# A change to a kernel

A Trainium2 kernel in Tile. Each change is traced through the code before it is run; then its result is given, and at the end why.

## The inputs

From the reference program:

~~~python
D_MODEL = 4096
BATCH = 1
SEQ = 256
DEPTH = 1
D_MIX = D_MODEL
D_POOL = D_MIX // 4
D_ATTN = D_MIX // 2
D_SSM = D_MIX - D_POOL - D_ATTN
POOL_WINDOWS = (2, 4, 8, 16)
N_POOL_GROUPS = len(POOL_WINDOWS)
POOL_GROUP = D_POOL // N_POOL_GROUPS
HEAD_DIM = 128
N_HEADS = D_ATTN // HEAD_DIM
Q_BLOCK = 128
SSM_GROUP = 16
N_SSM_GROUPS = D_SSM // SSM_GROUP
SSM_STATE = 64
D_IN = 2 * D_POOL + 4 * D_ATTN + 2 * D_SSM
EPS = 1e-6
kernel_name = "hybrid_pool_stickbreak_s5_parallel"
_SPLIT_SIZES = (D_POOL, D_POOL, D_ATTN, D_ATTN, D_ATTN, D_ATTN, D_SSM, D_SSM)
_SPLIT_OFFSETS = tuple(int(v) for v in np.cumsum(_SPLIT_SIZES)[:-1])
_drawn_inputs = setup_inputs
def setup_inputs(seed: int = 0) -> dict:
    key = jax.random.key(seed)
    ks = jax.random.split(key, 20)
    f32 = jnp.float32
    nrm = lambda k, shape, s: jax.random.normal(k, shape, f32) * s
    n_idx = jnp.arange(SSM_STATE, dtype=f32)
    return {
        "x": jax.random.normal(ks[0], (BATCH, SEQ, D_MODEL), f32),
        "ln_g": 1.0 + nrm(ks[1], (DEPTH, D_MODEL), 0.02),
        "w_in": nrm(ks[2], (DEPTH, D_MODEL, D_IN), D_MODEL ** -0.5),
        "w_pool": nrm(ks[3], (DEPTH, N_POOL_GROUPS, POOL_GROUP, POOL_GROUP), POOL_GROUP ** -0.5),
        "pool_scale": 1.0 + nrm(ks[4], (DEPTH, D_POOL), 0.1),
        "lam_re": -0.5 + nrm(ks[5], (DEPTH, N_SSM_GROUPS, SSM_STATE), 0.01),
        "lam_im": math.pi * n_idx + nrm(ks[6], (DEPTH, N_SSM_GROUPS, SSM_STATE), 0.01),
        "log_dt": jax.random.uniform(ks[7], (DEPTH, N_SSM_GROUPS), f32,
                                     math.log(1e-3), math.log(1e-1)),
        "b_re": nrm(ks[8], (DEPTH, N_SSM_GROUPS, SSM_STATE, SSM_GROUP), (2 * SSM_GROUP) ** -0.5),
        "b_im": nrm(ks[9], (DEPTH, N_SSM_GROUPS, SSM_STATE, SSM_GROUP), (2 * SSM_GROUP) ** -0.5),
        "c_re": nrm(ks[10], (DEPTH, N_SSM_GROUPS, SSM_GROUP, SSM_STATE), (2 * SSM_STATE) ** -0.5),
        "c_im": nrm(ks[11], (DEPTH, N_SSM_GROUPS, SSM_GROUP, SSM_STATE), (2 * SSM_STATE) ** -0.5),
        "d_skip": nrm(ks[12], (DEPTH, D_SSM), 1.0),
        "w_glu": nrm(ks[13], (DEPTH, D_SSM, 2 * D_SSM), D_SSM ** -0.5),
        "b_glu": nrm(ks[14], (DEPTH, 2 * D_SSM), 0.01),
        "branch_g": 1.0 + nrm(ks[15], (DEPTH, D_MIX), 0.02),
        "w_out": nrm(ks[16], (DEPTH, D_MIX, D_MODEL), (2 * DEPTH * D_MIX) ** -0.5),
        "final_g": 1.0 + nrm(ks[17], (D_MODEL,), 0.02),
    }
def setup_inputs(seed=0):
    import zlib
    import numpy as np
    out = dict(_drawn_inputs(seed))
    spreads = {}
    factors = {'ln_g': 4.689,
     'pool_scale': 2.977,
     'lam_re': 64.0,
     'lam_im': 41.112,
     'log_dt': 41.944,
     'b_re': 57.328,
     'b_im': 57.784,
     'c_re': 58.176,
     'c_im': 58.624,
     'b_glu': 29.004,
     'branch_g': 20.529,
     'final_g': 8.168}
    for name, (base, spread) in spreads.items():
        noise = np.random.default_rng([zlib.crc32(name.encode()), seed]).standard_normal(out[name].shape)
        drawn = base * np.exp(spread * noise) if base else spread * noise
        out[name] = __import__('jax').numpy.asarray(drawn.astype(out[name].dtype))
    for name, factor in factors.items():
        out[name] = (out[name] * factor).astype(out[name].dtype)
    return out
~~~

## The kernel

This version passes the check below. Parts that the changes do not touch are left out, as marked.

~~~python
import math
from collections import deque
import numpy as np
import concourse.bacc as bacc
import concourse.bass as bass
import concourse.tile as tile
from concourse import mybir
from concourse.bass_utils import run_bass_kernel_spmd
F32 = mybir.dt.float32
F32R = mybir.dt.float32r
BF16 = mybir.dt.bfloat16
I32 = mybir.dt.int32
AF = mybir.ActivationFunctionType
ALU = mybir.AluOpType
PSUM = bass.MemoryType.PSUM
P = 128
L = 256
D = 4096
KT = D // P
NU = 512
EPS = 1e-6
QS = 128.0 ** -0.5
WINDOWS = (2, 4, 8, 16)
G0 = 2.0 * math.sqrt(2.0 / math.pi)
MAGIC = 12582912.0
LOAD_AHEAD = 4
SPLIT_AHEAD = 2
HELD = 4
SUMS_AHEAD = 1
SEVEN = (2, 5, 7, 9, 11)
SQUARE_AT = (0, 1, 3, 4, 6, 7, 9, 10)
SSM_FROM = 30
SSM_RATE = 1.5
POOL_X, POOL_G, Q0, K0, V0, A_G, S_U, S_G = 0, 1024, 2048, 4096, 6144, 8192, 10240, 11264
IN_ORDER = (
    [("su", S_U + 512 * i) for i in range(2)]
    + [("px", POOL_X + 512 * i) for i in range(2)]
    + [("pg", POOL_G + 512 * i) for i in range(2)]
    + [("sg", S_G + 512 * i) for i in range(2)]
    + [("v", V0), ("q", Q0), ("k", K0)]
    + [("v", V0 + 512), ("q", Q0 + 512), ("k", K0 + 512)]
    + [("v", V0 + 1024), ("q", Q0 + 1024), ("k", K0 + 1024)]
    + [("glu", n) for n in (1024, 0, 1536, 512)]
    + [("v", V0 + 1536), ("q", Q0 + 1536), ("k", K0 + 1536)]
    + [("ag", A_G + 512 * i) for i in range(4)]
)
OUT_KT = list(range(0, 8)) + list(range(24, 32)) + list(range(8, 24))
N_SUB = 24 * 16 + 4 * 4 + 8 * 16
def body(tc, a, out, ctx):
    nc = tc.nc
    V, S, T = nc.vector, nc.scalar, nc.tensor
    ctx.enter_context(tc.manual_schedule(engines={mybir.EngineType.SP}))
    def side_dma(dst, src):
        d = S.dma_start(dst, src)
        tc.add_manual_dep(
            d.ins, state["gate"],
            mybir.DependencyInfo(mybir.DependencyClass.NoSync, mybir.DependencyReason.DATA),
            reason="after the first loads",
        )
    S.preload_act_table_set("natural_log_exp_and_others")
    def pool(name, bufs=1, **kw):
        return ctx.enter_context(tc.tile_pool(name=name, bufs=bufs, **kw))
    cp = pool("const")
# ... lines 64 to 68 left out
    def tt(o, x, y, op):
        V.tensor_tensor(o, x, y, op)
    def ts(o, x, s1, op0, s2=None, op1=None):
        if s2 is None:
            V.tensor_scalar(o, x, s1, None, op0)
        else:
            V.tensor_scalar(o, x, s1, s2, op0, op1)
    def stt(o, x, s, y, op0, op1):
        V.scalar_tensor_tensor(o, x, s, y, op0, op1)
    def act(o, x, f, **kw):
        S.activation(o, x, f, **kw)
    ident = cp.tile([P, P], F32, name="ident")
    tneg = cp.tile([P, P], F32R, name="tneg")
    oneneg = cp.tile([P, P], F32R, name="oneneg")
    identb = cp.tile([P, P], BF16, name="identb")
    maskb = cp.tile([P, P], BF16, name="maskb")
    ones = cp.tile([P, P], F32, name="ones")
    prm = cp.tile([P, 72], F32, name="prm")
    rtok = cp.tile([P, 2], F32, name="rtok")
    rrow = cp.tile([P, L], F32, name="rrow")
    ln_g = prm[:, 0:32]
    branch_g = prm[:, 32:64]
    d_skip = prm[:, 64:72]
    xhl = xp.tile([P, KT, 2, L], F32R, name="xhl")
    def rsqrt_mean(dst, ss, n, mean_over, tp, tag):
        m = tp.tile([P, n], F32, tag=tag, bufs=3, name="rs_m")
        t = tp.tile([P, n], F32, tag=tag, bufs=3, name="rs_t")
        ts(m, ss, 1.0 / mean_over, ALU.mult, EPS, ALU.add)
        act(t, m, AF.Ln)
        act(dst, t, AF.Exp, scale=-0.5)
        tt(t, dst, m, ALU.mult)
        stt(t, t, -0.5, dst, ALU.mult, ALU.mult)
        stt(dst, t, 1.5, dst, ALU.add, ALU.mult)
    wtiles, htiles = {}, {}
    held = []
    def load_first():
        w = wp.tile([P, 2, NU], F32, tag="w", bufs=LOAD_AHEAD, name="w")
        xt = bp.tile([P, 2, L], F32, tag="k4", bufs=6, name="xt")
        for j in range(2):
            nc.sync.dma_start(w[:, j, :], a["ws"][0, :, j, :])
            if j == 0:
                nc.sync.dma_start(prm, a["prm"])
            nc.sync.dma_start(xt[:, j, :], a["xT"][0, :, j, :])
        wtiles[0], xtiles[0] = w, xt
    def load(i):
        w = wp.tile([P, 2, NU], F32, tag="w", bufs=LOAD_AHEAD, name="w")
        nc.sync.dma_start(w, a["ws"][i])
        wtiles[i] = w
    def hi_lo(dst_hi, dst_lo, src):
        act(dst_hi, src, AF.Copy)
        tt(dst_lo, src, dst_hi.bitcast(F32), ALU.subtract)
    def seven(i):
        return i < N_SUB and subs[i][1] in SEVEN and units[subs[i][0]][0] == "out"
    def sums_seven(i):
        w = wtiles[i]
        left, right = w[:, :, 0:L], w[:, :, L:2 * L]
        t = bp.tile([P, 4, L], F32, tag="k4", bufs=6, name="t7")
        tt(t[:, 0:2, :], right, w[:, 0, :].rearrange("p (c m) -> p c m", c=2), ALU.subtract)
        tt(t[:, 2, :], right[:, 1, :], t[:, 0, :], ALU.subtract)
        tt(t[:, 3, :], left[:, 1, :], t[:, 2, :], ALU.subtract)
        sums = bp.tile([P, 2, 4, L], F32R, tag="k8", bufs=3, name="sums7")
        hi_lo(sums[:, 0], sums[:, 1], t)
        htiles[i] = sums
    def split_seven(i):
        w = wtiles.pop(i)
        raw = []
        for kk in range(2):
            n = L if kk == 0 else NU
            hi = wp.tile([P, NU], F32R, tag="hi", bufs=5, name="hi")
            lo = wp.tile([P, NU], F32R, tag="lo", bufs=5, name="lo")
            hi_lo(hi[:, 0:n], lo[:, 0:n], w[:, kk, 0:n])
            raw.append((hi, lo))
        htiles[i] = (raw, htiles[i])
    def mm_seven(i, s, ps, pp):
        (b11, b2), sums = htiles.pop(i)
        xa, xb, y = xhl[:, 2 * s], xhl[:, 2 * s + 1], state["s7"][s]
        lo_half, hi_half = slice(0, P), slice(P, L)
        first = s == SEVEN[0]
        last = s == SEVEN[-1]
        for o, stat, mov, begin, end in (
            (pp[0], xa[:, :, lo_half], [v[:, 0:L] for v in b11], first, last),
            (ps[:, 0, 0:L], xb[:, :, lo_half], [v[:, 0:L] for v in b2], False, False),
            (ps[:, 0, L:2 * L], y[:, 2], [v[:, L:2 * L] for v in b2], False, False),
            (pp[1], y[:, 0], [sums[:, h, 0] for h in range(2)], False, last),
            (pp[3], xa[:, :, hi_half], [sums[:, h, 1] for h in range(2)], first, last),
            (pp[2], y[:, 1], [sums[:, h, 2] for h in range(2)], False, last),
            (ps[:, 1, 0:L], xb[:, :, hi_half], [sums[:, h, 3] for h in range(2)], False, False),
        ):
            for k, (p, q) in enumerate(((0, 0), (0, 1), (1, 0))):
                T.matmul(o, stat[:, p, :], mov[q], start=begin and k == 0, stop=end and k == 2, skip_group_check=True)
    def join_seven(pp, xr):
        e = bp.tile([P, 4, L], F32, tag="k4", bufs=6, name="e7")
        act(e[:, 0, :], pp[0], AF.Copy)
        tt(e[:, 3, :], e[:, 0, :], pp[2], ALU.add)
        tt(e[:, 1, :], e[:, 3, :], pp[1], ALU.add)
        tt(e[:, 2, :], e[:, 3, :], pp[3], ALU.add)
        tt(e[:, 3, :], e[:, 2, :], pp[1], ALU.add)
        tt(xr, xr, e.rearrange("p (t c) m -> p t (c m)", t=2), ALU.add)
    def sums_of_rows(qp, srcs):
        state["s7"] = {}
        for s in SEVEN:
            xa, xb = srcs(2 * s), srcs(2 * s + 1)
            t = qp.tile([P, 3, P], F32, tag="t", bufs=1, name="ts")
            tt(t[:, 0, :], xa[:, P:L], xb[:, P:L], ALU.add)
            tt(t[:, 1, :], t[:, 0, :], xa[:, 0:P], ALU.subtract)
            tt(t[:, 2, :], xb[:, 0:P], t[:, 1, :], ALU.subtract)
            tt(xa[:, P:L], xa[:, 0:P], xa[:, P:L], ALU.subtract)
            y = qp.tile([P, 3, 2, P], F32R, name="s7_%d" % s)
            hi_lo(y[:, :, 0, :], y[:, :, 1, :], t)
            state["s7"][s] = y
            yield
    def split(i):
        if seven(i):
            return split_seven(i)
        w = wtiles.pop(i)
        for kk in range(2):
            if i < KT // 2:
                split_x(2 * i + kk)
            h = 2 * (i - N_SUB + HELD) + kk
            if h < 0:
                hi = wp.tile([P, NU], F32R, tag="hi", bufs=5, name="hi")
                lo = wp.tile([P, NU], F32R, tag="lo", bufs=5, name="lo")
            elif h < 6:
                if h % 2 == 0:
                    held.append(bp.tile([P, 2, 2, NU], F32R, tag="k8", bufs=3, name="held8"))
                hi, lo = held[-1][:, kk, 0, :], held[-1][:, kk, 1, :]
            else:
                held.append(bp.tile([P, 2, NU], F32R, tag="k4", bufs=6, name="held4"))
                hi, lo = held[-1][:, 0, :], held[-1][:, 1, :]
            made = S.activation(hi, w[:, kk, :], AF.Copy)
            if i == 12:
                state["gate"] = made.ins.name
            tt(lo, w[:, kk, :], hi.bitcast(F32), ALU.subtract)
            htiles[i, kk] = (hi, lo)
    def mm_tok(ps, stat, slot, hi, lo, first, last, toks=(0, 1)):
        for t in toks:
            sl = slice(t * P, t * P + P)
            T.matmul(ps[t], stat[:, slot, 0, sl], hi, start=first, stop=False)
            T.matmul(ps[t], stat[:, slot, 0, sl], lo, start=False, stop=False)
            T.matmul(ps[t], stat[:, slot, 1, sl], hi, start=False, stop=last)
    def mm_chan(ps, slot, hi, lo, first, last):
        for j in range(4):
            o = ps[:, j // 2, (j % 2) * L:(j % 2) * L + L]
            c = slice(j * P, j * P + P)
            T.matmul(o, hi[:, c], xhl[:, slot, 0, :], start=first and j % 2 == 0, stop=False, skip_group_check=True)
            T.matmul(o, hi[:, c], xhl[:, slot, 1, :], start=False, stop=False, skip_group_check=True)
            T.matmul(o, lo[:, c], xhl[:, slot, 0, :], start=False, stop=last, skip_group_check=True)
    state = {}
    xtiles = {}
    x_sums = cp.tile([P, 2, 8], F32, name="x_sums")
    def load_x(piece):
        xt = bp.tile([P, 2, L], F32, tag="k4", bufs=6, name="xt")
        nc.sync.dma_start(xt, a["xT"][piece])
        xtiles[piece] = xt
    def split_x(kt):
        xt = xtiles[kt // 2][:, kt % 2, :]
        act(xhl[:, kt, 0, :], xt, AF.Copy, scale=ln_g[:, kt:kt + 1])
        stt(xhl[:, kt, 1, :], xt, ln_g[:, kt:kt + 1], xhl[:, kt, 0, :].bitcast(F32), ALU.mult, ALU.subtract)
    def square_x(piece):
        xr = bp.tile([P, 2, NU], F32, tag="k4", bufs=6, name="xsq")
        nc.sync.dma_start(xr, a["xr"][piece])
        square_sums(x_sums, xr, piece)
    def norm_x():
        s = cp.tile([P, 2], F32, name="s_x", tag="s_b", bufs=2)
        V.tensor_reduce(s, x_sums, mybir.AxisListType.X, ALU.add)
        rsqrt_mean(rtok, s, 2, D, cp, "rs")
        ps2 = pk.tile([P, 512], F32, tag="ps", bufs=2, name="ps_r")
        for t in range(2):
            rb = cp.tile([P, P], F32, tag="rb", bufs=1, name="rb")
            ts(rb, ones, rtok[:, t:t + 1], ALU.mult)
            T.matmul(ps2[:, t * P:t * P + P], rb, ident, start=t == 0, stop=True, skip_group_check=True)
        V.tensor_copy(rrow, ps2[:, 0:L])
    def log1pexp_parts(z, l):
        act(l, z, AF.Abs)
        act(l, l, AF.Exp, scale=-1.0)
        act(l, l, AF.Ln, bias=1.0)
    def sigmoid_of(z, s):
        log1pexp_parts(z, s)
        stt(s, z, 0.0, s, ALU.min, ALU.subtract)
        act(s, s, AF.Exp)
    def transposed(y, kts, emit):
        for h in range(2):
            ps = pk.tile([P, 512], F32, tag="ps", bufs=2, name="ps_t")
            for c in range(2):
                for t in range(2):
                    T.transpose(ps[:, (c * 2 + t) * P:(c * 2 + t + 1) * P], y[:, t, (h * 2 + c) * P:(h * 2 + c + 1) * P], ident)
            for c in range(2):
                emit(kts[h * 2 + c], ps[:, c * L:c * L + L])
            yield
    def keep(dst):
        def emit(kt, ps):
            act(dst(kt), ps, AF.Copy, scale=branch_g[:, kt:kt + 1])
        return emit
    def direct(kt, ps):
        slot = OUT_KT.index(kt)
        g = branch_g[:, kt:kt + 1]
        act(xhl[:, slot, 0, :], ps, AF.Copy, scale=g)
        stt(xhl[:, slot, 1, :], ps, g, xhl[:, slot, 0, :].bitcast(F32), ALU.mult, ALU.subtract)
    def square_sums(dst, y, n):
        junk = bp.tile([P, 512], BF16, tag="junk", bufs=1, name="junk")
        for t in range(2):
            act(junk, y[:, t, :], AF.Square, accum_out=dst[:, t, n:n + 1])
    def branch_norm(parts, width):
        r = cp.tile([P, 2], F32, name="r_b%d" % width, tag="r_b", bufs=3)
        s = cp.tile([P, 2], F32, name="s_b", tag="s_b", bufs=2)
        V.tensor_reduce(s, parts, mybir.AxisListType.X, ALU.add)
        rsqrt_mean(r, s, 2, width, cp, "rs")
        return r
    def gated(y, r, g1, g2=None):
        for t in range(2):
            stt(y[:, t, :], y[:, t, :], r[:, t:t + 1], g1[:, t, :], ALU.mult, ALU.mult)
        if g2 is not None:
            tt(y, y, g2, ALU.mult)
    pool_sums = cp.tile([P, 2, 2], F32, name="pool_sums")
    ypool = {}
    def pool_unit(u, px):
        yp = bp.tile([P, 2, NU], F32, tag="k4", bufs=6, name="ypool")
        ypool[u] = yp
        for gg in range(2):
            g = 2 * u + gg
            band = ap.tile([P, 3 * P], F32, tag="band", bufs=1, name="band")
            side_dma(band, a["band"][g])
            wpl = ap.tile([P, 2, L], F32, tag="wpl", bufs=1, name="wpl")
            side_dma(wpl, a["wpl"][g])
            psc = ap.tile([P, L], F32, tag="psc", bufs=1, name="psc")
            side_dma(psc, a["psc"][g:g + 1, :].partition_broadcast(P))
            ps = pk.tile([P, 2, L], F32, tag="ps", bufs=2, name="ps_p")
            for c in range(2):
                cc = slice(gg * L + c * P, gg * L + c * P + P)
                T.matmul(ps[:, c, :], px[:, 0, cc], band[:, 0:L], start=c == 0, stop=False, skip_group_check=True)
                T.matmul(ps[:, c, P:L], px[:, 1, cc], band[:, L:L + P], start=False, stop=True, skip_group_check=True)
            yield
            pT = ap.tile([P, 2, L], F32, tag="pT", bufs=1, name="pT")
            act(pT, ps, AF.Copy)
            ps = pk.tile([P, 2, L], F32, tag="ps", bufs=2, name="ps_p2")
# ... lines 304 to 311 left out
    ypT = bp.tile([P, 8, L], F32, tag="k8", bufs=3, name="ypT")
    def pool_gate(u, z):
        sg = bp.tile([P, 2, NU], F32, tag="k4", bufs=6, name="sgm")
        sigmoid_of(z, sg)
        yield
        if u == 0:
            state["r_pool"] = branch_norm(pool_sums, 1024)
        gated(ypool[u], state["r_pool"], z, sg)
        yield
        y = ypool.pop(u)
        yield from transposed(y, [4 * u + c for c in range(4)], keep(lambda kt: ypT[:, kt, :]))
    uT = bp.tile([P, 8, L], F32, tag="k8", bufs=3, name="uT")
    glu = {}
    def ssm_params(sp, k):
        raw = sp.tile([P, 3, 32], F32, name="raw")
        nc.sync.dma_start(raw, a["lam"])
        lre, lim, ldt = raw[:, 0, :], raw[:, 1, :], raw[:, 2, :]
        def tmp(n):
            return sp.tile([P, 32], F32, name=n, tag="sm_" + n)
# ... lines 331 to 335 left out
        e1 = sp.tile([P, 32], I32, name="e1")
        e2 = sp.tile([P, 32], I32, name="e2")
        def exact_exp(o, x):
            ts(r, x, 170.0, ALU.min, -170.0, ALU.max)
            ts(n1, r, 1.4426950408889634, ALU.mult, MAGIC, ALU.add)
            ts(n1, n1, MAGIC, ALU.subtract)
            stt(r, n1, -0.693359375, r, ALU.mult, ALU.add)
            stt(r, n1, 2.12194440054690583e-4, r, ALU.mult, ALU.add)
            ts(q, r, 1.0 / 5040.0, ALU.mult)
            for c in (1.0 / 720, 1.0 / 120, 1.0 / 24, 1.0 / 6, 0.5, 1.0):
                stt(q, q, c, r, ALU.add, ALU.mult)
            ts(q, q, 1.0, ALU.add)
            ts(n2, n1, 0.5, ALU.mult, MAGIC, ALU.add)
            ts(n2, n2, MAGIC, ALU.subtract)
            tt(n1, n1, n2, ALU.subtract)
            ts(e1, n1, 127.0, ALU.add, 8388608.0, ALU.mult)
            ts(e2, n2, 127.0, ALU.add, 8388608.0, ALU.mult)
# ... lines 353 to 363 left out
        ts(n1, th, 1.0 / math.pi, ALU.mult, MAGIC, ALU.add)
        ts(n1, n1, MAGIC, ALU.subtract)
        stt(r, n1, -3.140625, th, ALU.mult, ALU.add)
        stt(r, n1, -9.67502593994140625e-4, r, ALU.mult, ALU.add)
        stt(r, n1, -(math.pi - 3.140625 - 9.67502593994140625e-4), r, ALU.mult, ALU.add)
        ts(n2, n1, 0.5, ALU.mult, MAGIC, ALU.add)
        ts(n2, n2, MAGIC, ALU.subtract)
        stt(n1, n2, -2.0, n1, ALU.mult, ALU.add)
        tt(n1, n1, n1, ALU.mult)
        ts(n1, n1, -2.0, ALU.mult, 1.0, ALU.add)
# ... lines 374 to 376 left out
        for c in (11, 9, 7, 5, 3):
            stt(q, q, (-1.0) ** ((c - 1) // 2) / math.factorial(c), w, ALU.add, ALU.mult)
        stt(q, q, 1.0, r, ALU.add, ALU.mult)
        e_re, e_im = k["pw"][:, 0, 0, :], k["pw"][:, 0, 1, :]
        tt(e_im, q, n1, ALU.mult)
        ts(q, w, -1.0 / math.factorial(14), ALU.mult)
        for c in (12, 10, 8, 6, 4, 2):
            stt(q, q, (-1.0) ** (c // 2) / math.factorial(c), w, ALU.add, ALU.mult)
        ts(q, q, 1.0, ALU.add)
        tt(e_re, q, n1, ALU.mult)
        yield
        f_re, f_im = k["f_re"], k["f_im"]
        tt(q, rho, e_re, ALU.mult)
        ts(q, q, 1.0, ALU.subtract)
        tt(w, rho, e_im, ALU.mult)
        tt(n1, lre, lre, ALU.mult)
# ... lines 393 to 400 left out
        tt(r, q, lim, ALU.mult)
        tt(f_im, f_im, r, ALU.subtract)
        tt(f_im, f_im, n1, ALU.mult)
        yield
        for m in range(1, 8):
# ... lines 406 to 408 left out
            tt(o_re, re, re, ALU.mult)
            tt(o_re, o_re, q, ALU.subtract)
            stt(o_im, re, 2.0, im, ALU.mult, ALU.mult)
        yield
        eb = k["eb"]
# ... lines 414 to 417 left out
    def rotate(e, pw, m, ta, tb):
        n = e.shape[1]
        ta, tb = ta[:, :, :, 0:m], tb[:, :, :, 0:m]
        src = e[:, :, :, 0:m]
        tt(ta, src, pw[:, 0, :].unsqueeze(2).unsqueeze(3).broadcast_to([P, n, 2, m]), ALU.mult)
        tt(tb, src, pw[:, 1, :].unsqueeze(2).unsqueeze(3).broadcast_to([P, n, 2, m]), ALU.mult)
        tt(e[:, :, 0, m:2 * m], ta[:, :, 0, :], tb[:, :, 1, :], ALU.subtract)
        tt(e[:, :, 1, m:2 * m], ta[:, :, 1, :], tb[:, :, 0, :], ALU.add)
        yield
    def ssm(sp, wait_u):
        k = {
            "rho": sp.tile([P, 32], F32, name="rho"),
            "f_re": sp.tile([P, 32], F32, name="f_re"),
            "f_im": sp.tile([P, 32], F32, name="f_im"),
            "pw": sp.tile([P, 8, 2, 32], F32, name="pw"),
            "eb": sp.tile([P, 32, 2, 16], F32, name="eb"),
            "ta": sp.tile([P, 512], F32, name="ta"),
            "tb": sp.tile([P, 512], F32, name="tb"),
# ... lines 436 to 438 left out
        for ct in range(8):
# ... lines 440 to 442 left out
            cr = sp.tile([P, 4, 2, 32], F32, tag="cr", bufs=1, name="cr")
            side_dma(cr, a["cbd"][ct])
            cf = sp.tile([P, 4, 2, 32], F32, tag="cf", bufs=1, name="cf")
# ... lines 446 to 452 left out
            for half in range(2):
                et = sp.tile([P, 2, 2, L], F32, tag="et", name="et")
                g2 = slice(4 * ct + 2 * half, 4 * ct + 2 * half + 2)
                V.tensor_copy(et[:, :, :, 0:16], k["eb"][:, g2, :, :])
                for m in range(4, 8):
                    n = 1 << m
                    for j in range(2):
                        c, sn = (pw[:, m, x, 4 * ct + 2 * half + j:4 * ct + 2 * half + j + 1] for x in range(2))
                        tr = sp.tile([P, 2, P], F32, tag="zl"[j] + "g", bufs=1, name="tr")
# ... lines 462 to 465 left out
                u3 = sp.tile([96, 2, L], F32, tag="u3", bufs=1, name="u3")
# ... lines 467 to 470 left out
                b3 = sp.tile([96, 2, 2, P], F32, tag="b3", bufs=1, name="b3")
                side_dma(b3, a["bst"][2 * ct + half])
                u3r = sp.tile([96, 2, L], F32R, tag="u3r", bufs=1, name="u3r")
                b3r = sp.tile([96, 2, 2, P], F32R, tag="b3r", bufs=1, name="b3r")
# ... lines 475 to 479 left out
                for j in range(2):
                    pr = 4 * ct + 2 * half + j
                    ps = pk.tile([P, 2, L], F32, tag="ps", bufs=2, name="ps_bu")
# ... lines 483 to 490 left out
                    s = sp.tile([P, 2, L], F32, tag="s", bufs=4, name="s")
# ... lines 492 to 502 left out
                    yield
                    tt(s[:, 0, :], ta[:, 0, :], tb[:, 1, :], ALU.subtract)
                    tt(s[:, 1, :], ta[:, 1, :], tb[:, 0, :], ALU.add)
                    ss.append(s)
                    yield
            ps = pk.tile([P, 512], F32, tag="ps", bufs=2, name="ps_y")
# ... lines 509 to 512 left out
            y = sp.tile([P, L], F32, tag="yg", bufs=1, name="y")
            z = sp.tile([P, L], F32, tag="zg", bufs=1, name="z")
            l = sp.tile([P, L], F32, tag="lg", bufs=1, name="l")
            stt(y, uT[:, ct, :], d_skip[:, ct:ct + 1], ps[:, 0:L], ALU.mult, ALU.add)
            act(z, y, AF.Square)
            ts(z, z, 0.044715 * G0, ALU.mult, G0, ALU.add)
# ... lines 519 to 523 left out
    att_sums = cp.tile([P, 2, 4], F32, name="att_sums")
    def attention(lp, g, vt, qt, kt):
        ao = lp.tile([P, 2, NU], F32, name="ao%d" % g)
        aout[g] = ao
        for pair in range(2):
            z = pk.tile([P, 4, L], F32, tag="pz", bufs=1, name="ps_z")
            z0, z1 = z[:, 0:2, :], z[:, 2, :].rearrange("p (c m) -> p c m", c=2)
            for j in range(2):
                h = 2 * pair + j
                T.matmul(z0[:, j, :], kt[:, h, 0:P], qt[:, h, :], start=j == 0, stop=False, skip_group_check=True)
                T.matmul(z1[:, j, :], kt[:, h, P:L], qt[:, h, P:L], start=j == 0, stop=False, skip_group_check=True)
            mb = maskb.unsqueeze(1).broadcast_to([P, 2, P])
            T.matmul(z0[:, :, 0:P], identb, mb, start=False, stop=False, skip_group_check=True)
            T.matmul(z1, identb, mb, start=False, stop=False, skip_group_check=True)
            yield
            zz = z[:, 0:3, :]
            l = apool.tile([P, 3, L], F32, tag="al", bufs=1, name="al")
            log1pexp_parts(zz, l)
            yield
            stt(l, zz, 0.0, l, ALU.max, ALU.add)
            hi = apool.tile([P, 3, L], F32R, tag="ah", bufs=1, name="ah")
            lo = apool.tile([P, 3, L], F32R, tag="ax", bufs=1, name="ax")
            act(hi, l, AF.Copy)
            tt(lo, l, hi.bitcast(F32), ALU.subtract)
            yield
            for part in (hi, lo):
                l1 = part[:, 2, :].rearrange("p (c m) -> p c m", c=2)
                T.matmul(z0, tneg, part[:, 0:2, :], start=False, stop=False, skip_group_check=True)
                T.matmul(z0[:, :, P:L], oneneg, l1, start=False, stop=part is lo, skip_group_check=True)
                T.matmul(z1, tneg, l1, start=False, stop=part is lo, skip_group_check=True)
            yield
            w = apool.tile([P, 3, L], F32, tag="al", bufs=1, name="aw")
            act(w, zz, AF.Exp)
            yield
            po = pk.tile([P, 2, 2, P], F32, tag="ps", bufs=2, name="ps_av")
            for j in range(2):
                hs = slice((2 * pair + j) * P, (2 * pair + j) * P + P)
                w1 = w[:, 2, j * P:j * P + P]
                T.matmul(po[:, 0, j, :], w[:, j, 0:P], vt[:, 0, hs], start=j == 0, stop=True, skip_group_check=True)
                T.matmul(po[:, 1, j, :], w[:, j, P:L], vt[:, 0, hs], start=False, stop=False, skip_group_check=True)
                T.matmul(po[:, 1, j, :], w1, vt[:, 1, hs], start=False, stop=True, skip_group_check=True)
            yield
            V.tensor_copy(ao[:, :, pair * L:pair * L + L], po.rearrange("p t c m -> p t (c m)"))
# ... lines 567 to 569 left out
    def att_gate(lp, u, z):
        sg = bp.tile([P, 2, NU], F32, tag="k4", bufs=6, name="sgm")
        sigmoid_of(z, sg)
        yield
        if u == 0:
            state["r_att"] = branch_norm(att_sums, 2048)
        y = aout[u]
        gated(y, state["r_att"], z, sg)
        yield
        kts = [8 + 4 * u + c for c in range(4)]
        if u < 3:
            if u == 0:
                state["yaT"] = lp.tile([P, 12, L], F32, tag="h16", name="yaT")
            dst = state["yaT"]
            yield from transposed(y, kts, keep(lambda kt: dst[:, kt - 8, :]))
        else:
            yield from transposed(y, kts, direct)
    cur = {}
    def scaled(ps, name):
        z = bp.tile([P, 2, NU], F32, tag="k4", bufs=6, name=name)
        for t in range(2):
            act(z[:, t, :], ps[:, t, :], AF.Copy, scale=rtok[:, t:t + 1])
        return z
    def chan_scaled(dst, ps, scale=None):
        row = rrow.unsqueeze(1).broadcast_to([P, 2, L])
        for h in range(2):
            src = ps[:, h, :].rearrange("p (c m) -> p c m", c=2)
            if scale is None:
                tt(dst[:, 2 * h:2 * h + 2, :], src, row, ALU.mult)
            else:
                stt(dst[:, 2 * h:2 * h + 2, :], src, scale, row, ALU.mult, ALU.mult)
    ssm_q, side_q = deque(), deque()
    def pump(q, n):
        while q and n > 0:
            try:
                if next(q[0], "end") == "end":
                    q.popleft()
                    continue
            except StopIteration:
                q.popleft()
                continue
            n -= 1
    def drain(q):
        pump(q, 1 << 30)
    units = []
    for kind, c in IN_ORDER:
        units.append((kind, c, 8 if kind == "glu" else KT))
    for n in range(8):
        units.append(("out", n, KT))
    subs = []
    for ui, (kind, c, nk) in enumerate(units):
        for s in range(nk // 2):
            subs.append((ui, s))
    assert len(subs) == N_SUB
    nth = {}
# ... lines 625 to 629 left out
    ap = early_ctx.enter_context(tc.tile_pool(name="early", bufs=1))
    sp = ssm_ctx.enter_context(tc.tile_pool(name="ssm", bufs=1, side="right"))
    lp = None
    ep = None
    apool = None
    ssm_q.append(ssm(sp, lambda ct: ct < u_done[0]))
    glu_sums = cp.tile([P, 2, 2], F32, name="glu_sums")
    out_sums = cp.tile([P, 2, 8], F32, name="out_sums")
    sgate = None
    def constants():
        nc.sync.dma_start(ident, a["cst"][0])
        V.memset(ones, 1.0)
        for i, dst in ((1, tneg), (2, oneneg), (3, maskb)):
            raw = cp.tile([P, P], F32, name="raw", tag="rb", bufs=1)
            nc.sync.dma_start(raw, a["cst"][i])
            act(dst, raw, AF.Copy)
        V.tensor_copy(identb, ident)
    def start_att():
        nonlocal apool
        drain(side_q)
        early_ctx.close()
        apool = att_ctx.enter_context(tc.tile_pool(name="att", bufs=1, reuse_waits="tile"))
    def start_late():
        nonlocal lp
        drain(ssm_q)
        ssm_ctx.close()
        lp = late_ctx.enter_context(tc.tile_pool(name="late", bufs=1, side="right", reuse_waits="tile"))
    def start_end():
        nonlocal ep
        drain(side_q)
        late_ctx.close()
        ep = end_ctx.enter_context(tc.tile_pool(name="end", bufs=1, side="right", reuse_waits="tile"))
        state["o"] = ep.tile([P, 2, D], F32, name="o")
    def y_src(i):
        return ypT[:, i, :] if i < 8 else state["ysT"][:, i - 8, :] if i < 16 else state["yaT"][:, i - 16, :]
    def start_out(n):
        if n == 0:
            start_end()
        if n % 2 == 0:
            pz = pk.tile([P, 4, L], F32, tag="pz", bufs=1, name="ps_7")
            pp = [pz[:, j, :] for j in range(4)]
        else:
            pz = [pk.tile([P, 2, L], F32, tag="ps", bufs=2, name="ps_7%d" % j) for j in range(2)]
            pp = [pz[j // 2][:, j % 2, :] for j in range(4)]
        return pp
    def load_out(n):
        xr = bp.tile([P, 2, NU], F32, tag="k4", bufs=6, name="xr")
        nc.sync.dma_start(xr, a["xr"][n])
        fg = ep.tile([P, NU], F32, tag="fg", bufs=2, name="fg")
        nc.sync.dma_start(fg, a["fg"][n:n + 1, :].partition_broadcast(P))
        return xr, fg
    def finish(kind, c, n, ps):
        nonlocal sgate
        if kind == "su":
            if n == 0:
                state["ps0"] = ps
                return
            chan_scaled(uT[:, 4:8, :], ps)
            u_done[0] = 8
        elif kind == "px":
            side_q.append(pool_unit(n, scaled(ps, "px")))
        elif kind == "pg":
            side_q.append(pool_gate(n, scaled(ps, "pgz")))
        elif kind == "sg":
            if n == 0:
                sgate = bp.tile([P, 2, 2 * NU], F32, tag="k8", bufs=3, name="sgate")
            z = scaled(ps, "sgz")
            def sgate_gen(z=z, n=n):
                sg = bp.tile([P, 2, NU], F32, tag="k4", bufs=6, name="sgm")
                sigmoid_of(z, sg)
                yield
                tt(sgate[:, :, n * NU:n * NU + NU], z, sg, ALU.mult)
                yield
            side_q.append(sgate_gen())
        elif kind == "v":
            cur["v"] = scaled(ps, "vt")
        elif kind in ("q", "k"):
            t = bp.tile([P, 4, L], F32, tag="k4", bufs=6, name=kind + "t")
            chan_scaled(t, ps, QS if kind == "q" else None)
            cur[kind] = t
            if kind == "k":
                if apool is None:
                    start_att()
                if n == 2:
                    start_late()
                side_q.append(attention(apool if n < 2 else lp, n, cur["v"], cur["q"], cur["k"]))
        elif kind == "glu":
            bias = lp.tile([P, NU], F32, tag="bias", bufs=1, name="bias")
            side_dma(bias, a["bgl"][n:n + 1, :].partition_broadcast(P))
            y = bp.tile([P, 2, NU], F32, tag="k4", bufs=6, name="gl")
            tt(y, ps, bias.unsqueeze(1).broadcast_to([P, 2, NU]), ALU.add)
            if n % 2 == 0:
                def gate_gen(y=y):
                    sg = bp.tile([P, 2, NU], F32, tag="k4", bufs=6, name="gs")
                    glu["sg"] = sg
                    sigmoid_of(y, sg)
                    yield
                side_q.append(gate_gen())
            else:
                def val_gen(y=y, n=n):
                    tt(y, y, glu.pop("sg"), ALU.mult)
                    yield
                    square_sums(glu_sums, y, n // 2)
                    yield
                    glu[n // 2] = y
                    if n == 3:
                        r = branch_norm(glu_sums, 1024)
                        ysT = bp.tile([P, 8, L], F32, tag="k8", bufs=3, name="ysT")
                        state["ysT"] = ysT
                        for u in range(2):
                            yu = glu.pop(u)
                            gated(yu, r, sgate[:, :, u * NU:u * NU + NU])
                            yield
                            yield from transposed(yu, [24 + 4 * u + c for c in range(4)], keep(lambda kt: ysT[:, kt - 24, :]))
                side_q.append(val_gen())
        elif kind == "ag":
            z = scaled(ps, "agz")
            if n == 2:
                drain(side_q)
                att_ctx.close()
                qp = ctx.enter_context(tc.tile_pool(name="rows", bufs=1, reuse_waits="tile"))
                side_q.append(sums_of_rows(qp, y_src))
            side_q.append(att_gate(lp, n, z))
            if n == 3:
                for i in range(28):
                    hi_lo(xhl[:, i, 0, :], xhl[:, i, 1, :], y_src(i))
        elif kind == "out":
            xr, fg = state["rest"]
            o = state["o"][:, :, n * NU:n * NU + NU]
            tt(o, ps, xr, ALU.add)
            for t in range(2):
                act(xr[:, t, :], o[:, t, :], AF.Square, accum_out=out_sums[:, t, n:n + 1])
            tt(o, o, fg.unsqueeze(1).broadcast_to([P, 2, NU]), ALU.mult)
    def split_glu():
        hhl = lp.tile([P, 8, 2, L], F32R, tag="h16", name="hhl")
        for i in range(8):
            act(hhl[:, i, 0, :], uT[:, i, :], AF.Copy)
            tt(hhl[:, i, 1, :], uT[:, i, :], hhl[:, i, 0, :].bitcast(F32), ALU.subtract)
        return hhl
    loaded = split_to = 0
    hhl = None
    delayed = []
    for i, (ui, s) in enumerate(subs):
# ... lines 773 to 777 left out
        if ui == 1 and s == 12:
            with tc.high_priority():
                norm_x()
                chan_scaled(uT[:, 0:4, :], state.pop("ps0"))
            u_done[0] = 4
        while loaded < min(len(subs), i + 1 + LOAD_AHEAD):
            if loaded == 0:
                load_first()
            else:
                if loaded < KT // 2:
                    load_x(loaded)
                load(loaded)
            loaded += 1
        while split_to < min(len(subs), i + 1 + SPLIT_AHEAD):
            split(split_to)
            split_to += 1
            if seven(split_to + SUMS_AHEAD):
                sums_seven(split_to + SUMS_AHEAD)
        if s == 0:
            ps = pm.tile([P, 2, NU], F32, tag="pm", bufs=2, name="pm")
            psl = [ps[:, t, :] for t in range(2)]
            if kind == "glu" and hhl is None:
                hhl = split_glu()
            if kind == "out":
                state["sums"] = start_out(c)
        if kind == "out" and s == SEVEN[2]:
            state["rest"] = load_out(c)
        if kind == "out" and s in SEVEN:
            mm_seven(i, s, ps, state["sums"])
            if s == SEVEN[-1]:
                join_seven(state["sums"], state["rest"][0])
        else:
            for kk in range(2):
                hi, lo = htiles.pop((i, kk))
                slot = 2 * s + kk
                first, last = slot == 0, slot == nk - 1
                if kind in ("su", "q", "k"):
                    mm_chan(ps, slot, hi, lo, first, last)
                else:
                    late = i >= N_SUB - HELD
                    mm_tok(psl, hhl if kind == "glu" else xhl, slot, hi, lo, first, last, (0,) if late else (0, 1))
                    if late:
                        delayed.append((slot, hi, lo, last))
        if s == nk // 2 - 1:
            n = nth.get(kind, 0)
# ... lines 823 to 825 left out
            if kind == "ag" and n == 3:
                drain(side_q)
        pump(side_q, 3)
        if i >= SSM_FROM:
            want = (i - SSM_FROM) * SSM_RATE
            while ssm_steps[0] < want and ssm_q:
                pump(ssm_q, 1)
                ssm_steps[0] += 1
    o = state["o"]
    n = 7
    ns = slice(n * NU, n * NU + NU)
    xr, fg = state["rest"]
    for t in range(2):
        if t == 1:
            for slot, hi, lo, last in delayed:
                mm_tok(psl, xhl, slot, hi, lo, False, last, (1,))
        tt(o[:, t, ns], psl[t], xr[:, t, :], ALU.add)
        act(xr[:, t, :], o[:, t, ns], AF.Square, accum_out=out_sums[:, t, n:n + 1])
        r = cp.tile([P, 1], F32, name="r_out%d" % t)
        ss = cp.tile([P, 1], F32, name="ss_out%d" % t)
# ... lines 846 to 848 left out
        for h in range(4):
# ... lines 850 to 854 left out
            if h == 3:
                stt(o[:, t, ns], o[:, t, ns], r, fg, ALU.mult, ALU.mult)
                cs = slice(h * 1024, D)
            nc.sync.dma_start(out[rows, cs], o[:, t, cs])
    end_ctx.close()
def layout(x, ln_g, w_in, w_pool, pool_scale, lam_re, lam_im, log_dt, b_re, b_im, c_re, c_im,
# ... lines 861 to 863 left out
    w_in, w_glu, w_out = np.asarray(w_in)[0], np.asarray(w_glu)[0], np.asarray(w_out)[0]
    ws = np.empty((N_SUB, P, 2, NU), f)
    at = 0
    def put(w, cols, order):
        nonlocal at
        n = len(order) // 2
        v = w.reshape(-1, P, w.shape[1])[order, :, cols:cols + NU]
        ws[at:at + n] = v.reshape(n, 2, P, NU).transpose(0, 2, 1, 3)
        at += n
    for kind, c in IN_ORDER:
# ... lines 874 to 896 left out
    def rows(v):
        return np.asarray(v).reshape(32, 2 * 64).T
    lam = np.stack([rows(np.asarray(lam_re)[0]), rows(np.asarray(lam_im)[0]),
                    rows(np.repeat(np.asarray(log_dt)[0][:, None], 64, axis=1))], axis=1).astype(f)
    bst = np.zeros((16, 3, 2, 16, 2, 2, 2, 64), f)
    cbd = np.zeros((8, 2, 64, 4, 2, 2, 16), f)
    for ci, (b, c) in enumerate(((b_re, c_re), (b_im, c_im))):
        b = np.asarray(b)[0].reshape(16, 2, 2, 64, 16)
        c = np.asarray(c)[0].reshape(8, 4, 2, 16, 64)
        for g2 in range(2):
            for blk in range(3):
                bst[:, blk, g2, :, :, ci, g2, :] = b[:, :, g2].transpose(0, 3, 1, 2)
            cbd[:, g2, :, :, ci, g2, :] = c[:, :, g2].transpose(0, 3, 1, 2)
    return {
        "ws": ws,
        "xT": np.ascontiguousarray(x.T.reshape(16, 2, P, L).transpose(0, 2, 1, 3)),
        "xr": np.ascontiguousarray(x.reshape(2, P, 8, NU).transpose(2, 1, 0, 3)),
# ... lines 914 to 924 left out
def build(nc, arrays):
    from contextlib import ExitStack
    a = {k: nc.dram_tensor("in_" + k, v.shape, mybir.dt.from_np(v.dtype), kind="ExternalInput").ap() for k, v in arrays.items()}
    out = nc.dram_tensor("out", (L, D), F32, kind="ExternalOutput").ap()
    with tile.TileContext(nc, schedule_with_timeline_sim=True) as tc:
        with ExitStack() as ctx:
            body(tc, a, out, ctx)
def kernel(**inputs):
    arrays = layout(**inputs)
    nc = bacc.Bacc("TRN2", target_bir_lowering=False, num_devices=1)
    build(nc, arrays)
    r = run_bass_kernel_spmd(nc, [{"in_" + k: v for k, v in arrays.items()}], core_ids=[0])
    return np.asarray(r.results[0]["out"]).reshape(1, L, D)
~~~

## The check

Each version is built for the chip and then run in the instruction-level simulator with its race detector on. The run must end, and the outputs must be finite and agree with the reference within bounds. A version can fail by a data race, a semaphore race, a deadlock, NaN or inf, wrong values, a read of memory that it has not written, or a refusal by the build. The simulator fills memory that was never written with NaN and refuses most reads of bytes that still belong to an earlier tile. Tile gives a tile its slot at its first write; tiles of one tag take their slots in the order in which the code first writes them, while other ready work may be reordered; a deadlock over slots is found when the kernel is built.

## Change 1, to the kernel above

~~~diff
--- before.py
+++ after.py
@@ -26,8 +26,8 @@
 LOAD_AHEAD = 4
 SPLIT_AHEAD = 2
 HELD = 4
-SUMS_AHEAD = 1
-SEVEN = (2, 5, 7, 9, 11)
+SUMS_LOAD_AHEAD = 8
+SEVEN = (1, 4, 7, 10, 13)
 SQUARE_AT = (0, 1, 3, 4, 6, 7, 9, 10)
 SSM_FROM = 30
 SSM_RATE = 1.5
@@ -48,7 +48,7 @@
 N_SUB = 24 * 16 + 4 * 4 + 8 * 16
 def body(tc, a, out, ctx):
     nc = tc.nc
-    V, S, T = nc.vector, nc.scalar, nc.tensor
+    V, S, T, G = nc.vector, nc.scalar, nc.tensor, nc.gpsimd
     ctx.enter_context(tc.manual_schedule(engines={mybir.EngineType.SP}))
     def side_dma(dst, src):
         d = S.dma_start(dst, src)
@@ -99,7 +99,7 @@
         tt(t, dst, m, ALU.mult)
         stt(t, t, -0.5, dst, ALU.mult, ALU.mult)
         stt(dst, t, 1.5, dst, ALU.add, ALU.mult)
-    wtiles, htiles = {}, {}
+    wtiles, htiles, stiles = {}, {}, {}
     held = []
     def load_first():
         w = wp.tile([P, 2, NU], F32, tag="w", bufs=LOAD_AHEAD, name="w")
@@ -119,16 +119,17 @@
         tt(dst_lo, src, dst_hi.bitcast(F32), ALU.subtract)
     def seven(i):
         return i < N_SUB and subs[i][1] in SEVEN and units[subs[i][0]][0] == "out"
-    def sums_seven(i):
-        w = wtiles[i]
-        left, right = w[:, :, 0:L], w[:, :, L:2 * L]
+    def load_sums(i):
         t = bp.tile([P, 4, L], F32, tag="k4", bufs=6, name="t7")
-        tt(t[:, 0:2, :], right, w[:, 0, :].rearrange("p (c m) -> p c m", c=2), ALU.subtract)
-        tt(t[:, 2, :], right[:, 1, :], t[:, 0, :], ALU.subtract)
-        tt(t[:, 3, :], left[:, 1, :], t[:, 2, :], ALU.subtract)
+        nc.sync.dma_start(t.rearrange("p q m -> p (q m)").rearrange("p (k n) -> p k n", k=2), a["ws"][i])
+        G.dma_start(t[:, 0:2, :], a["ws"][i][:, :, L:2 * L], accum_op=ALU.add)
+        G.dma_start(t[:, 3, :], t[:, 0, :], accum_op=ALU.add)
+        G.dma_start(t[:, 2, :], t[:, 3, :], accum_op=ALU.add)
+        stiles[i] = t
+    def split_sums(i):
         sums = bp.tile([P, 2, 4, L], F32R, tag="k8", bufs=3, name="sums7")
-        hi_lo(sums[:, 0], sums[:, 1], t)
-        htiles[i] = sums
+        hi_lo(sums[:, 0], sums[:, 1], stiles.pop(i))
+        return sums
     def split_seven(i):
         w = wtiles.pop(i)
         raw = []
@@ -138,7 +139,7 @@
             lo = wp.tile([P, NU], F32R, tag="lo", bufs=5, name="lo")
             hi_lo(hi[:, 0:n], lo[:, 0:n], w[:, kk, 0:n])
             raw.append((hi, lo))
-        htiles[i] = (raw, htiles[i])
+        htiles[i] = (raw, split_sums(i))
     def mm_seven(i, s, ps, pp):
         (b11, b2), sums = htiles.pop(i)
         xa, xb, y = xhl[:, 2 * s], xhl[:, 2 * s + 1], state["s7"][s]
@@ -151,8 +152,8 @@
             (ps[:, 0, L:2 * L], y[:, 2], [v[:, L:2 * L] for v in b2], False, False),
             (pp[1], y[:, 0], [sums[:, h, 0] for h in range(2)], False, last),
             (pp[3], xa[:, :, hi_half], [sums[:, h, 1] for h in range(2)], first, last),
-            (pp[2], y[:, 1], [sums[:, h, 2] for h in range(2)], False, last),
-            (ps[:, 1, 0:L], xb[:, :, hi_half], [sums[:, h, 3] for h in range(2)], False, False),
+            (pp[2], y[:, 1], [sums[:, h, 3] for h in range(2)], False, last),
+            (ps[:, 1, 0:L], xb[:, :, hi_half], [sums[:, h, 2] for h in range(2)], False, False),
         ):
             for k, (p, q) in enumerate(((0, 0), (0, 1), (1, 0))):
                 T.matmul(o, stat[:, p, :], mov[q], start=begin and k == 0, stop=end and k == 2, skip_group_check=True)
@@ -160,18 +161,18 @@
         e = bp.tile([P, 4, L], F32, tag="k4", bufs=6, name="e7")
         act(e[:, 0, :], pp[0], AF.Copy)
         tt(e[:, 3, :], e[:, 0, :], pp[2], ALU.add)
-        tt(e[:, 1, :], e[:, 3, :], pp[1], ALU.add)
+        stt(e[:, 1, :], e[:, 3, :], -1.0, pp[1], ALU.mult, ALU.subtract)
         tt(e[:, 2, :], e[:, 3, :], pp[3], ALU.add)
-        tt(e[:, 3, :], e[:, 2, :], pp[1], ALU.add)
+        stt(e[:, 3, :], e[:, 2, :], -1.0, pp[1], ALU.mult, ALU.subtract)
         tt(xr, xr, e.rearrange("p (t c) m -> p t (c m)", t=2), ALU.add)
     def sums_of_rows(qp, srcs):
         state["s7"] = {}
         for s in SEVEN:
             xa, xb = srcs(2 * s), srcs(2 * s + 1)
             t = qp.tile([P, 3, P], F32, tag="t", bufs=1, name="ts")
-            tt(t[:, 0, :], xa[:, P:L], xb[:, P:L], ALU.add)
-            tt(t[:, 1, :], t[:, 0, :], xa[:, 0:P], ALU.subtract)
-            tt(t[:, 2, :], xb[:, 0:P], t[:, 1, :], ALU.subtract)
+            tt(t[:, 0, :], xb[:, P:L], xa[:, P:L], ALU.subtract)
+            stt(t[:, 1, :], t[:, 0, :], -1.0, xa[:, 0:P], ALU.mult, ALU.subtract)
+            tt(t[:, 2, :], xb[:, 0:P], t[:, 1, :], ALU.add)
             tt(xa[:, P:L], xa[:, 0:P], xa[:, P:L], ALU.subtract)
             y = qp.tile([P, 3, 2, P], F32R, name="s7_%d" % s)
             hi_lo(y[:, :, 0, :], y[:, :, 1, :], t)
@@ -788,11 +789,11 @@
                     load_x(loaded)
                 load(loaded)
             loaded += 1
+        if seven(i + SUMS_LOAD_AHEAD):
+            load_sums(i + SUMS_LOAD_AHEAD)
         while split_to < min(len(subs), i + 1 + SPLIT_AHEAD):
             split(split_to)
             split_to += 1
-            if seven(split_to + SUMS_AHEAD):
-                sums_seven(split_to + SUMS_AHEAD)
         if s == 0:
             ps = pm.tile([P, 2, NU], F32, tag="pm", bufs=2, name="pm")
             psl = [ps[:, t, :] for t in range(2)]
~~~

### Trace

1. The diff, hunk by hunk.
 - Constants: `SUMS_AHEAD` goes, `SUMS_LOAD_AHEAD = 8` comes, and `SEVEN` becomes (1, 4, 7, 10, 13).
 - `G = nc.gpsimd`; a new dict `stiles`.
 - `sums_seven` (four DVE subtractions) becomes `load_sums`: one SP DMA and three accumulating GpSimd DMAs into a `k4` tile. `split_sums` fills a `k8` tile.
 - `split_seven` calls `split_sums`.
 - `mm_seven` swaps sums indices 2 and 3.
 - `join_seven`: two adds become `stt` with -1.0.
 - `sums_of_rows`: signs of t0, t1, t2.
 - Main loop: `load_sums(i + 8)` ahead of the splits; the old call goes.

2. `load_sums` layout. `t` is [P, 4, 256], filled through the view (p, k=2, n=512). So q0 = l0 (k0 left), q1 = r0, q2 = l1, q3 = r1. The first accumulate adds `a["ws"][i][:, :, L:2 * L]`, that is (r0, r1), to q0 and q1, with shape [P, 2, 256] on both sides. q0 = l0+r0 and q1 = r0+r1. Next q3 = r1+l0+r0, then q2 = l1+q3. All four planes are written by the first DMA before any is added to.

3. Are the accumulates legal and ordered? The Trainium skill's DMA page ties accumulation to the GpSimd queue, where `G.dma_start` issues it. The same page warns that two DMAs on one queue are not ordered and that an accumulate needs the earlier completion. Each of the four touches planes of the same tile `t` that the previous one wrote, so Tile sees the dependency and places the semaphore wait. The suspicion closes on the tile-tracked operands.

4. Algebra. Let A11 = `xa` low, A21 = `xa` high, A12 = `xb` low, A22 = `xb` high, B11 = l0, B12 = r0, B21 = l1, B22 = r1. The rows give y0 = A22-A21, y1 = A21-A22-A11, y2 = A12+y1. With S = B11+B12+B22, U = pp0+pp2 = A11·B11 + y1·S = (A21-A22)S - A11(B12+B22).
 - Quadrant 12: -U - pp1 + y2·B22, with pp1 = (A22-A21)(B11+B12), leaves A11·B12 + A12·B22.
 - Quadrant 21: U + (A11-A21)(B12+B22) + A22(B21+S) leaves A21·B11 + A22·B21.
 - Quadrant 22: -(U+pp3) - pp1 leaves A21·B12 + A22·B22.
 - Quadrant 11: pp0 + A12·B21.
All four are right, so the signs hold together.

5. `k4` slots, six of them, O being the first "out" sub. A t7 for sub s is loaded at s-8 and read at s-2, when `split` reaches it. Steady order: t10, t13, xr0, t17, t20, e0, t23, t26, t29, xr1, t33, t36, e1. t23 follows t10 by six, and t10 is split at trip O+8, before t23's load at O+15. t29 follows xr0, finished at O+15, before O+21. xr1 follows t17, split at O+15. Every releasing reader is earlier in program order than the SP load, so no cycle on SP appears.

6. The last unit, where 13 now falls inside the HELD range. Subs N_SUB-4..-1 have s = 12..15. s = 12 makes held8 at h = 0, s = 13 goes through `split_seven`, s = 14 makes a second held8 at h = 4, and s = 15 makes two held4 tiles. The `held[-1]` uses are consistent. `delayed` collects s = 12, 14, 15 for t = 1; s = 13 writes both halves through `mm_seven` with `stop=False` into `ps`. Slot 31 still closes the group. In `k8`, held8, sums7(13), held8 need the slot of sums7(10), which its matmuls release.

7. PSUM starts. `first` now belongs to s = 1: `pp[0]` and `pp[3]` carry start. `ps[:, 0]` and `ps[:, 1]` were started at s = 0, slot 0, by `mm_tok`, since 0 is not in `SEVEN`. For pp, pairs (0,1) and (2,3) share a bank. `pp[0]` starts bank one before `pp[1]`, and `pp[3]` starts bank two before `pp[2]`. These match the listed order, so no bits are cleared late.

8. Moved reads in `sums_of_rows`: who writes each source before it runs? For each s it reads `srcs(2 * s)` and `srcs(2 * s + 1)` through `y_src`.
 - s = 1: `ypT` 2, 3. s = 4: `ysT` 0, 1 (index 8, 9). s = 7: `ysT` 6, 7. These are written by earlier drained generators.
 - s = 10: index 20, 21, so `yaT` planes 4, 5.
 - s = 13: index 26, 27, so `yaT` planes 10, 11.
The former largest, 11, reached planes 6, 7.

9. Writers of `yaT`. In `att_gate`, `kts = [8 + 4 * u + c ...]` and `dst[:, kt - 8, :]`, so u = 0 writes planes 0..3, u = 1 writes 4..7 and u = 2 writes 8..11. Planes 10 and 11 come only from u = 2.

10. Is u = 2 done by then? `finish` for "ag", n == 2, does `drain(side_q)`, which completes u = 0 and u = 1. Then `side_q.append(sums_of_rows(qp, y_src))` comes first and `side_q.append(att_gate(lp, n, z))` second. `pump` takes `q[0]` and pops it only when exhausted. So all five trips of `sums_of_rows` are emitted before the first instruction of `att_gate(lp, 2, z)`. The trip s = 13 emits `tt(t[:, 0, :], xb[:, P:L], xa[:, P:L], ALU.subtract)` on planes 11 and 10, which nothing under `yaT` has written.

11. Could reordering rescue it? The dependency runs the other way: the later write by u = 2 has to wait for this read. Tile keeps the emitted order, so the read comes first on every schedule. The planes lie in tag "h16", one slot, formerly `hhl` ([P, 8, 2, 256], 16 KiB per partition). Plane 10 starts at 10 KiB, so the bytes belong to the earlier tile.

12. A consequence after it: `tt(xa[:, P:L], xa[:, 0:P], xa[:, P:L], ALU.subtract)` also works on plane 10, and u = 2 later overwrites the difference. Values for s = 13 would be wrong even if the read were let through.

13. Weighing. The new DMA accumulates, the signs, the slots and the held tail close. The read of `yaT` planes 10 and 11 before their only writer is certain on every schedule and comes first, before any output value could be compared. The forecast is that the run stops on a read of bytes never written under that tile and still those of `hhl`.

Verdict before the run: it reads memory that it has not written, or goes out of bounds (chance of passing: 3 in 100).

### Result

The version read memory that it had not written, or went out of bounds.

~~~text
RuntimeError: Attempt to read data for sbuf tensor yaT_12208 (id: 2243) accessed memory that's potentially conflicting with
  - hhl_9819 (line 765, 
~~~

## Trying a fix

Step 10 found this fault. `yaT_12208` (id 2243) is the tensor being read, and `hhl_9819`, attributed to line 765 before the message is cut, is the earlier "h16" tile. A repair must emit `att_gate(lp, 2, z)` before `sums_of_rows`; swapping the appends keeps `SEVEN` intact.

~~~diff
--- before.py
+++ after.py
@@ -750,6 +750,7 @@
                 att_ctx.close()
                 qp = ctx.enter_context(tc.tile_pool(name="rows", bufs=1, reuse_waits="tile"))
+            side_q.append(att_gate(lp, n, z))
+            if n == 2:
                 side_q.append(sums_of_rows(qp, y_src))
-            side_q.append(att_gate(lp, n, z))
             if n == 3:
                 for i in range(28):
~~~

The u = 2 generator now writes `yaT` planes 8 to 11 before trip s = 13 reads 10 and 11. About ten `pump` steps remain after the append, three per sub, and sixteen subs pass before n == 3 copies `y_src` into `xhl`, so the differences are in place. The swap adds no tile. The remaining risk is a fault hidden behind this one, chiefly in the accumulating DMAs or the slots at the tail. Chance of passing: 77 in 100.

The patched version passed the check.

The run confirms the cure; the patched version was not run on a chip. The cause's "A repair must emit `att_gate(lp, 2, z)` before `sums_of_rows`" is too strong: only the trip s = 13 needs that place. The trips s = 1, 4, 7 and 10 now also stand behind the gate in `side_q`, which gives up their earlier emission. No part of the change is lost. No call of `finish` is printed; the try's count of subs takes it to stand in the left-out lines 823 to 825, at a unit's last sub.

## Why change 1 failed

The rule comes from the check's statement: the simulator refuses most reads of bytes that still belong to an earlier tile. Before the change the largest member of `SEVEN` was 11, whose planes 6 and 7 were written by u = 1 and drained earlier. By the code a chip would compute wrong values (not run): the s = 13 sums would be built from old bytes, and u = 2 would then overwrite the difference left in plane 10.

The trace in hindsight. The forecast before the first run was right. Steps 8 to 10 decided it, and they hold; step 11 rightly named the earlier owner of the bytes. Step 12 named a second harm, the overwritten difference in plane 10. The patched version does not have it, since s = 13 runs after u = 2. The patched version also keeps the accumulating DMAs and the sign changes unaltered, which settles steps 3 and 4 as far as the check goes. Of the four subtractions that step 1 counts in `sums_seven`, one is that of `hi_lo`, which `split_sums` keeps; the DMAs replace the other three.

To carry over. When a change alters the indices that a queued generator reads, map each new index to its tile plane and to the writer of that plane, and check that the write is emitted before the read. Where both are generators in one queue that runs each to its end, the writer's generator must stand ahead of the reader's.
